# A change to a kernel

A Trainium2 kernel in raw Bass. Each change is traced through the code before it is run; then its result is given, and at the end why.

## The inputs

From the reference program:

~~~python
D_MODEL = 1024
BATCH = 1
SEQ = 256
DEPTH = 1
CHUNK = 64
D_MIX = D_MODEL
D_LRU = D_MIX // 2
D_SGU = D_MIX - D_LRU
LRU_HEADS = 8
LRU_HEAD_DIM = D_LRU // LRU_HEADS
CONV_WIDTH = 4
LRU_C = 8.0
SGU_HEADS = 8
SGU_HEAD_DIM = D_SGU // SGU_HEADS
SGU_BLOCK = 128
N_GROUPS = 4
EXPERTS_PER_GROUP = 8
N_EXPERTS = N_GROUPS * EXPERTS_PER_GROUP
TOP_K = 2
D_EXPERT = D_MODEL // 2
MOE_BLOCK = 512
EPS = 1e-6
DEPTH_2 = 2
HEAD_DIM = 64
A_HEADS = 8
B_HEADS = 4
C_HEADS = 4
A_WIDTH = A_HEADS * HEAD_DIM
B_WIDTH = B_HEADS * HEAD_DIM
C_WIDTH = C_HEADS * HEAD_DIM
MIX_WIDTH = A_WIDTH + B_WIDTH + C_WIDTH
MOBA_BLOCK = 256
MOBA_TOPK = 3
MOBA_QCHUNK = 128
RET_CHUNK = 256
MLSTM_CHUNK = 128
PAD_MULT = 256
CONV_K = 4
RMS_EPS = 1e-6
HEAD_NORM_EPS = 1e-5
ROPE_BASE = 10000.0
SPLIT_SIZES = [A_WIDTH] * 4 + [B_WIDTH] * 4 + [C_WIDTH] * 5 + [C_HEADS, C_HEADS]
N_IN = sum(SPLIT_SIZES)
_drawn_inputs = setup_inputs
def setup_inputs(seed=0):
    out = dict(first_inputs(seed))
    for name, value in second_inputs(seed + 1).items():
        if name != "x":
            out[name + "_2"] = value
    return out
def setup_inputs(seed=0):
    import zlib
    import numpy as np
    out = dict(_drawn_inputs(seed))
    spreads = {}
    factors = {'norm1_g': 2.972,
     'conv_b': 2.888,
     'gate_a_b': 44.829,
     'gate_i_b': 32.68,
     'sgu_ln_g': 14.647,
     'sgu_ln_b': 7.894,
     'sgu_b': 8.0,
     'norm2_g': 3.75,
     'router_group_b': 8.0,
     'router_expert_b': 23.737,
     'final_g': 10.508,
     'conv_b_2': 6.296,
     'ret_norm_w_2': 110.163,
     'mlstm_norm_w_2': 100.754,
     'final_norm_w_2': 24.297}
    for name, (base, spread) in spreads.items():
        noise = np.random.default_rng([zlib.crc32(name.encode()), seed]).standard_normal(out[name].shape)
        drawn = base * np.exp(spread * noise) if base else spread * noise
        out[name] = __import__('jax').numpy.asarray(drawn.astype(out[name].dtype))
    for name, factor in factors.items():
        out[name] = (out[name] * factor).astype(out[name].dtype)
    return out
~~~

## The kernel

This version passes the check below. Parts that the changes do not touch are left out, as marked.

~~~python
from contextlib import ExitStack
import numpy as np
import concourse.bass as bass
from concourse import mybir
F32 = mybir.dt.float32
F32R = mybir.dt.float32r
ALU = mybir.AluOpType
ACT = mybir.ActivationFunctionType
AX = mybir.AxisListType.X
T = 256
NS = 8
CAP = 64
NE = 32
NP = NE // 2
# ... lines 15 to 21 stand in the diff
NCOLS = _at
CONST = {}
_at = 0
for _n, _w in (("ident", 128), ("ones", 128), ("one", 256), ("iota", 64), ("low", 128), ("iotam", 32), ("bd", 128), ("negd", 384),
               ("mneg", 256), ("decay", 1024), ("cos", 256), ("sin", 256), ("selm", 512)):
    CONST[_n] = (_at, _w)
    _at += _w
NCONST = _at
# ... lines 30 to 41 stand in the diff
def build(nc, p, out):
    pe, act, dve, pool, sp = nc.tensor, nc.scalar, nc.vector, nc.gpsimd, nc.sync
    with ExitStack() as ctx:
# ... lines 45 to 48 left out
        bank = [ctx.enter_context(nc.psum_tensor(f"bank{i}", [128, 512], F32)) for i in range(8)]
        def overlay(**shapes):
            with ExitStack() as side:
                return [side.enter_context(nc.sbuf_tensor(n, [128, *shape], F32)) for n, shape in shapes.items()]
# ... lines 53 to 65 left out
        _, rMh = overlay(gapX1=(768,), rMh=(384,))
# ... lines 67 to 70 left out
        late, X3, rs, spare, rt, rows, yT, X2 = overlay(late=(NCONST - EARLY,), X3=(3, 256), rs=(T,), spare=(2 * T,), rt=(T,), rows=(1024,), yT=(8, T),
                                                 X2=(3, 384))
        _, rMl = overlay(gap_rMl=(NCONST - EARLY + 768 + 768 + 256 + 1024 + 2048 + 768,), rMl=(384,))
        (more,) = overlay(more=(2, 4096))
        sb("both", NCONST - EARLY + 768 + 768 + 256 + 1024 + 2048 + 1152)
        (ring,) = overlay(ring=(NS - 2, 4096))
        raw0, _, raw1, _, raw2, _, raw3, _, HH, HL, YH, YL = overlay(
# ... lines 78 to 83 stand in the diff
            return cols[:, COLS[name][0] + i:COLS[name][0] + i + n]
        def con(name, a=0, n=None):
            at, w = CONST[name]
            src, at = (cst, at) if at < EARLY else (late, at - EARLY)
            return src[:, at + a:at + (w if n is None else a + n)]
        def v3(a, j):
            return a.rearrange("p (j n) -> p j n", j=j)
# ... lines 91 to 96 left out
        ident = con("ident")
# ... lines 98 to 110 left out
        turns_of = [[n for n in range(len(stream)) if slot_of[n] == i] for i in range(NS)]
# ... lines 112 to 114 left out
        ASIDE, SOONER = 18, 26
        s_aside, s_sooner = sem("s_aside"), sem("s_sooner")
# ... lines 117 to 134 stand in the diff
                return (s_aside if n == ASIDE else s_sooner), 32
            if half and n in HALVED:
# ... lines 137 to 142 left out
        s_spl, s_proj, s_fill, s_xp, s_cv, s_conv, s_gv, s_ln, s_lnroot, s_sig, s_a, s_aa, s_lru = (
            sem("s_" + n) for n in ("spl", "proj", "fill", "xp", "cv", "conv", "gv", "ln", "lnroot", "sig", "a", "aa", "lru"))
# ... lines 145 to 147 left out
        s_pm, s_pick, s_pwT, s_pg, s_pwt, s_gath, s_xg0, s_xg1, s_up, s_silu, s_mul, s_acT, s_aT, s_down, s_ygh, s_ygl, s_sct, s_add = (
            sem("s_" + n) for n in ("pm", "pick", "pwT", "pg", "pwt", "gath", "xg0", "xg1", "up", "silu", "mul", "acT", "aT",
                                    "down", "ygh", "ygl", "sct", "add"))
        s_hi, s_lo, s_hh, s_hl, s_unit, s_sqx, s_sqy, s_st2, s_rt2, s_rs, s_rcT, s_xs = (
            sem("s_" + n) for n in ("hi", "lo", "hh", "hl", "unit", "sqx", "sqy", "st2", "rt2", "rs", "rcT", "xs"))
        s_cp, s_cc0, s_cc, s_cg, s_gate, s_gabs, s_bcv, s_av, s_br, s_rope, s_ropp, s_aq, s_ak, s_gm, s_gs, s_cgs = (
# ... lines 154 to 156 left out
        s_gcT, s_gc, s_em, s_mM, s_mW, s_mE, s_mS, s_mX, s_mO, s_den, s_yc = (
# ... lines 158 to 194 left out
        def freed(n, half=1):
            if n in ADA:
                i = ADA.index(n)
                return (s_fma, 8 * (i - 3)) if i in ROWS else (s_mod, i + 1 if i < 4 else i - 5)
            if n in W_IN:
                return s_proj, (2, 4, 10, 12)[W_IN.index(n)]
            if n in W_OUT:
                return s_proj, (16, 19)[W_OUT.index(n)]
            q, r = divmod(n - 18, 6)
            return (s_up, 4 * q + 1 + 2 * (r // 2) + half) if r < 4 else (s_down, 2 * q + 1 + half)
# ... lines 205 to 252 left out
        def modulate_pe(i, rows=range(8)):
# ... lines 254 to 547 left out
        def log1p_dve(x, y, z, w, signal, at):
            dve.tensor_scalar(z, x, 2.0, None, ALU.add).then_inc(signal, 1)
            yield
            dve.wait_ge(signal, at + 1)
            dve.reciprocal(w, z).then_inc(signal, 1)
            yield
            dve.wait_ge(signal, at + 2)
            dve.tensor_tensor(y, x, w, ALU.mult).then_inc(signal, 1)
            yield
            dve.wait_ge(signal, at + 3)
            dve.tensor_tensor(z, y, y, ALU.mult).then_inc(signal, 1)
            yield
            dve.wait_ge(signal, at + 4)
            dve.tensor_scalar(w, z, 1 / 17, None, ALU.mult).then_inc(signal, 1)
            for i, d in enumerate((15, 13, 11, 9, 7, 5, 3)):
                yield
                dve.wait_ge(signal, at + 5 + i)
                dve.scalar_tensor_tensor(w, w, 1 / d, z, ALU.add, ALU.mult).then_inc(signal, 1)
            yield
            dve.wait_ge(signal, at + 12)
            dve.scalar_tensor_tensor(y, w, 1.0, y, ALU.add, ALU.mult).then_inc(signal, 1)
            yield
            dve.wait_ge(signal, at + 13)
            dve.tensor_scalar(y, y, 2.0, None, ALU.mult).then_inc(signal, 1)
            yield
# ... lines 573 to 582 left out
            dve.tensor_tensor(gw, col("fg", 0, 8), col("nw2", 0, 8), ALU.mult).then_inc(s_gw, 1)
# ... lines 584 to 586 left out
                dve.tensor_scalar(crep[:, k, :], con("one", 0, 32), cs[:, k:k + 1], None, ALU.mult).then_inc(s_gw, 1)
            dve.memset(sums[:, :, 0], 1 / 1024).then_inc(s_gw, 1)
            dve.scalar_tensor_tensor(sums[:, :, 1], col("fg", 0, 8), 1 / 1024, col("fg", 0, 8), ALU.mult, ALU.mult).then_inc(s_gw, 1)
# ... lines 590 to 679 left out
            dve.scalar_tensor_tensor(s1, modc[:, 32:40], 1.0, col("g2n", 0, 8), ALU.add, ALU.mult).then_inc(s_s1, 1)
# ... lines 681 to 1102 left out
        def second_block():
            cp = v3(scr[:, 0:1040], 4)
            cc = v3(scr[:, 1040:2064], 4)
            cg, co, bg = (v3(scr[:, 2064 + 512 * i:2576 + 512 * i], 2) for i in range(3))
# ... lines 1107 to 1109 left out
            br, bt, tmp4 = (v3(scr[:, 8736 + 1024 * i:9760 + 1024 * i], 4) for i in range(3))
            squares = v3(scr[:, 3600:5648], 8)
# ... lines 1112 to 1119 stand in the diff
            yr, yrT = flat(br[:, 0:2, :]), br[:, 2:4, :]
            squared = (flat(co), flat(tmp4[:, 0:2, :]))
# ... lines 1122 to 1131 left out
            RCOL, RS = (5, 10), (7, 12)
# ... lines 1133 to 1147 left out
                return bank[(7, 6)[i]][:, 0:260].rearrange("p (h d) -> p h d", h=4)
            def take(chain, n):
# ... lines 1150 to 1166 stand in the diff
                if whole(l, u, k):
                    return unit_arrival(u)
                for n, (m, v, i) in enumerate(PIECES):
                    at, c = rows_of(v, i)
                    if (m, v) == (l, u) and at <= k < at + c:
                        return s_lo, n + 1
            def pieces_up_to(l, u, i):
                l, u = (l, u) if u < NU else (l + 1, u - NU)
                return max([n + 1 for n, (m, v, x) in enumerate(PIECES) if m < l or (m, v) == (l, u) and x <= i], default=0)
# ... lines 1176 to 1182 stand in the diff
                return (X1[:, 2, :], X2[:, 2, :], X1[:, 0, :], X1[:, 1, :])[h]
            def a_bank(h):
                return bank[(0, 1, 2, 6)[h % 4]]
            taken = {"high": 0, "low": 0}
            def high(l, u, i=3):
                for N in range(taken["high"], pieces_up_to(l, u, i)):
                    U, (src, hi, _) = split_of(N)
                    act.wait_ge(*unit_arrival(U))
                    if ahead(U):
                        act.wait_ge(s_unit, U - 3)
                    act.activation(part(hi), src, ACT.Copy).then_inc(s_hi, 1)
                    taken["high"] = N + 1
            def low(l, u, i=3):
                for N in range(taken["low"], pieces_up_to(l, u, i)):
                    _, (src, hi, lo) = split_of(N)
                    dve.wait_ge(s_hi, N + 1)
                    dve.tensor_tensor(part(lo), src, hi, ALU.subtract).then_inc(s_lo, 1)
                    taken["low"] = N + 1
# ... lines 1201 to 1239 left out
            def again(signal):
# ... lines 1241 to 1246 left out
                for k in range(8):
# ... lines 1248 to 1254 stand in the diff
                        for a in range(4):
# ... lines 1256 to 1258 left out
                sp.wait_ge(s_unit, 2 * NU - 2)
# ... lines 1260 to 1266 left out
            def second_pe():
                def start(l, u):
                    free = {8: (s_bcv, 5 * l + 2), 9: (s_br, 2 * l + 1), 10: (s_br, 2 * l + 2),
                            11: (s_aq, 2 * l + 1), 12: (s_ak, 2 * l + 1), 13: (s_av, 2 * l + 1), 14: (s_av, 2 * l + 2),
                            15: (s_aq, 2 * l + 2), 16: (s_ak, 2 * l + 2), 17: (s_cg, l + 1), 18: (s_gm, 4 * l + 2),
                            19: (s_gm, 4 * l + 3), 20: (s_gm, 4 * l + 4), 21: (s_xo, 4 * l + 1)}
                    if l:
# ... lines 1274 to 1288 stand in the diff
                                         start=first, stop=last, skip_group_check=True)
                    for a, (x, y) in enumerate(((wh, hi), (wh, lo), (wl, hi))):
                        t = pe.matmul(ps[:, T * j:T * j + T], part(x[:, k, 128 * j:128 * j + 128]), part(y[:, k, :]), start=first and a == 0,
                                      stop=last and a == 2, skip_group_check=True)
                    return t
# ... lines 1294 to 1316 stand in the diff
                        if k % 4 == 0:
                            pe.wait_ge(*made(l, u, k))
                            pe.wait_ge(*made(l, u + 1, k))
                        wl, wh = (halves[:, at:at + 2, x, T * k:T * k + T] for x in range(2))
# ... lines 1321 to 1324 left out
                        if k == 7:
                            t.then_inc(s_unit, 2)
                        yield
                def out_by_token(u, order, halves_of, ready):
                    at = (NU + u) % 4
                    ps = {j: start(1, u + j) for j in halves_of}
                    for i, k in enumerate(order):
                        if halves_of[0] == 0:
                            pe.wait_ge(*ready(k))
                            if i % 4 == 0:
                                pe.wait_ge(*made(1, u, k))
                                pe.wait_ge(*made(1, u + 1, k))
                        wl, wh = (halves[:, at:at + 2, x, T * k:T * k + T] for x in range(2))
# ... lines 1338 to 1342 left out
                def pair(l, u, order, piece, ready):
                    ps = [start(l, u), start(l, u + 1)]
                    for i, k in enumerate(order):
                        pe.wait_ge(*ready(k))
                        for x in range(2):
# ... lines 1348 to 1351 left out
                            if i == 7:
                                t.then_inc(s_unit, 1)
# ... lines 1354 to 1368 left out
                def spread_pe(value, half):
                    pe.wait_ge(s_rs, value)
# ... lines 1371 to 1377 stand in the diff
                def spread_row(ps, chosen, high, low):
                    pe.matmul(ps, part(chosen), part(high[0:4, 0:T]), start=True, stop=False)
                    return pe.matmul(ps, part(chosen), part(low[0:4, 0:T]), start=False, stop=True)
                def m_rows(l, j):
                    if j:
# ... lines 1383 to 1389 stand in the diff
                def m_scores(l, j):
                    if j:
                        pe.wait_ge(s_mX, 4 * l + 2)
                    else:
                        pe.wait_ge(s_cc, 4 * l + 4)
                        if l == 0:
                            pe.wait_ge(s_gm, 1)
# ... lines 1397 to 1484 left out
                for l in range(2):
                    both = pair(l, 0, range(8), 2, h_ready(l))
# ... lines 1487 to 1491 left out
                    else:
                        take(both, 6)
                        pe.wait_ge(s_gw, 11)
                        for k in range(8):
                            pe.wait_ge(s_sqx, 8 + k // 2 + 1)
                            t = sum_squares(bank[7], k, sums[:, k, :])
                            if k == 1:
                                take(both, 1)
                        t.then_inc(s_st2, 1)
# ... lines 1501 to 1511 stand in the diff
                    tile(l, 6, 0)
# ... lines 1513 to 1566 left out
                    else:
                        both = pair(l, U_OUT, late, 4, y_ready(l))
# ... lines 1569 to 1573 left out
            def second_act():
# ... lines 1575 to 1577 left out
                def conv(l, j):
                    act.wait_ge(s_cp, 2 * l + j // 2 + 1)
                    act.activation(cc[:, j, :], cp[:, j, 3:3 + T], ACT.Identity, bias=col("cb2", 4 * l + j),
                                   scale=col("cw2", 16 * l + 12 + j)).then_inc(s_cc0, 1)
                def conv_silu(l, j):
# ... lines 1583 to 1590 stand in the diff
                    act.wait_ge(s_unit, NU * l + u + 2)
                    act.wait_ge(s_rs, RCOL[l])
                    for i in range(2):
# ... lines 1594 to 1603 stand in the diff
                    act.activation(em(l), gc(l, 8, 8), ACT.Exp, scale=-1.0).then_inc(s_em, 1)
                def m_exp(l, h):
                    for i, (a, z) in enumerate(((0, 256), (256, 384))):
# ... lines 1607 to 1624 left out
                def norm_weights(l, r):
                    act.wait_ge(s_nT, 2 * l + r + 1)
                    for c in range(2):
                        t = act.activation((ymT, yrT)[r][:, c, :], bank[6 + r][:, T * c:T * c + T], ACT.Copy,
                                           scale=col(("mn", "rn")[r], 2 * l + c))
# ... lines 1630 to 1646 left out
                def gate(l, name):
                    n = ("bg", "ag0", "ag1").index(name)
                    dst = (bg, ag[:, 0:2, :], ag[:, 2:4, :])[n]
                    act.wait_ge(s_gm, 4 * l + n + 2)
# ... lines 1651 to 1654 left out
                def y_high(l, n):
                    k = (6, 4, 0, 2)[n]
                    act.wait_ge(*((s_yn, 2 * l + 1), (s_yn, 2 * l + 2), (s_yg, 2 * l + 1), (s_yg, 2 * l + 2))[n])
                    if l and n == 0:
# ... lines 1659 to 1670 stand in the diff
                    else:
                        act.wait_ge(s_xo, 4)
# ... lines 1673 to 1687 stand in the diff
                    high(l, 7)
                    row_halves(l)
                    for j in range(4):
# ... lines 1691 to 1745 left out
                    for i in range(4):
                        if l:
# ... lines 1748 to 1751 left out
                            if f:
                                act.wait_ge(s_rs, 14)
                                act.wait_ge(s_sqy, 5 + i)
                                act.activation(root[:, j:j + 1], sums2[:, j, 1:2], ACT.Sqrt, bias=rest[:, j:j + 1],
                                               scale=1 / 1024).then_inc(s_rt2, 1)
# ... lines 1757 to 1765 left out
            def second_pool():
                def rope(l, i):
# ... lines 1768 to 1770 left out
                    pool.tensor_tensor(tmp4[:, a, :], br[:, a + 1, :], con("sin"), ALU.mult).then_inc(s_ropp, 1)
                    pool.tensor_tensor(tmp4[:, a + 1, :], br[:, a + 1, :], con("cos"), ALU.mult).then_inc(s_ropp, 1)
# ... lines 1773 to 1775 left out
            def second_dve():
                def scaled(l, u, dst, signal):
                    U = NU * l + u
                    dve.wait_ge(s_unit, U + 1)
                    dve.tensor_tensor(dst, v3(unit_bank(l, u)[:, :], 2), rs[:, :].unsqueeze(1).broadcast_to([128, 2, T]), ALU.mult).then_inc(signal, 1)
                def taps(l, j):
                    for i, tap in enumerate((2, 1, 0)):
# ... lines 1783 to 1786 left out
                        dve.scalar_tensor_tensor(cc[:, j, :], cp[:, j, tap:tap + T], col("cw2", 16 * l + 4 * tap + j), cc[:, j, :],
# ... lines 1788 to 1825 stand in the diff
                    a, c = 2 * i, 8 * l + 4 * i
                    dve.wait_ge(s_br, 2 * l + i + 1)
                    dve.tensor_tensor(bt[:, a, :], br[:, a, :], con("cos"), ALU.mult).then_inc(s_rope, 1)
                    dve.tensor_tensor(bt[:, a + 1, :], br[:, a, :], con("sin"), ALU.mult).then_inc(s_rope, 1)
# ... lines 1830 to 1832 left out
                    dve.tensor_tensor(bt[:, a, :], bt[:, a, :], tmp4[:, a, :], ALU.subtract).then_inc(s_rope, 1)
# ... lines 1834 to 1837 left out
                def m_log(l, h):
                    ps = bank[2][:, T * (h % 2):T * (h % 2) + T]
# ... lines 1840 to 1843 left out
                    dve.scalar_tensor_tensor(X1[:, h % 2, 0:256], ps, -1.0, con("mneg"), ALU.mult, ALU.add).then_inc(s_mW, 1)
# ... lines 1845 to 1937 left out
                    dve.scalar_tensor_tensor(xT[:, k, :], xT[:, k, :], col("fg", k), rstd[:, :], ALU.mult, ALU.mult).then_inc(s_xs, 1)
# ... lines 1939 to 1945 left out
                def scale(l):
# ... lines 1947 to 1954 left out
                    else:
                        dve.wait_ge(s_rt2, 1)
                        dve.reciprocal(first, root).then_inc(s_rs, 1)
                        dve.wait_ge(s_rs, 1)
                        dve.tensor_tensor(mean, first, first, ALU.mult).then_inc(s_rs, 1)
                        dve.wait_ge(s_rs, 2)
                        dve.tensor_tensor(mean, mean, bank[7][:, 1:4:2], ALU.mult).then_inc(s_rs, 1)
                        yield
                        dve.wait_ge(s_rt2, 2)
                        dve.reciprocal(rcol, root).then_inc(s_rs, 1)
                        dve.wait_ge(s_rs, 4)
                        dve.tensor_tensor(rcol, rcol, first, ALU.mult).then_inc(s_rs, 1)
# ... lines 1967 to 1973 left out
                        dve.tensor_copy(rstd[:, :], bank[6][:, T:2 * T]).then_inc(s_rs, 1)
                        yield
# ... lines 1976 to 1982 stand in the diff
                def residual(l, i):
                    U = NU * l + U_OUT + i
                    dve.wait_ge(s_unit, U + 1)
# ... lines 1986 to 1992 left out
                def residual_tok(i):
                    j, f = i % 2, i // 2
                    dve.wait_ge(s_unit, (NU + 20, NU + 20, NU + 21, NU + 22)[i])
                    if i == 0:
                        dve.wait_ge(s_tok, MOVED)
                    at = xtok[:, j, 512 * f:512 * f + 512]
                    dve.tensor_tensor(at, unit_bank(1, U_OUT + (0, 1, 2, 3)[i])[:, :], at, ALU.add).then_inc(s_xo, 1)
# ... lines 2000 to 2006 left out
                def rest_tok(j):
                    dve.wait_ge(s_sqy, 5 + j)
                    dve.tensor_scalar(rest[:, j:j + 1], sums2[:, j, 0:1], 1 / 1024, 1e-6, ALU.mult, ALU.add).then_inc(s_rs, 1)
                def scale_tok(j):
                    dve.wait_ge(s_rt2, 4 + j)
                    dve.reciprocal(rcol[:, j:j + 1], root[:, j:j + 1]).then_inc(s_rs, 1)
                    dve.wait_ge(s_rs, 15 + j)
                    dve.wait_ge(s_xs, 11 + j)
                    dve.tensor_scalar(ytok[:, j, 512:1024], ytok[:, j, 512:1024], rcol[:, j:j + 1], None, ALU.mult).then_inc(s_od, 1)
# ... lines 2016 to 2019 left out
                    dve.tensor_tensor(squares[:, 0:2, :], squares[:, 0:2, :], squares[:, 2 * i:2 * i + 2, :], ALU.add).then_inc(s_sqx, 1)
# ... lines 2021 to 2067 stand in the diff
                    values_center(l)
                    m_weigh(l, 0)
# ... lines 2070 to 2181 left out
            e.wait_ge(s_pos, 4)
# ... lines 2183 to 2190 stand in the diff
        for U in (4, 5):
            sp.dma_start(unit_place(U), unit_source(U)).then_inc(unit_signal(U), 16)
        sp.wait_ge(*freed(max(turns_of[6])))
# ... lines 2194 to 2232 left out
    return np.ascontiguousarray(np.concatenate([t[n] for n in CONST], 1))
def kernel(**inputs):
    import concourse.bacc as bacc
    from concourse.bass_utils import run_bass_kernel_spmd
# ... lines 2237 to 2252 stand in the diff
        d = np.zeros((128, 4, 128), np.float32)
# ... lines 2254 to 2265 left out
    def halves(a):
        return [a + 64 * h + d for s in (0, 32) for h in range(4) for d in range(s, s + 32)]
    order = (list(range(0, 1536)) + halves(2048) + halves(2304) + list(range(3072, 3584)) + list(range(2560, 2816))
# ... lines 2269 to 2276 stand in the diff
            rows = w.shape[0] // 128
            a[:, 0:rows * n] = w[:, at:at + n].reshape(rows, 128, n).transpose(1, 0, 2).reshape(128, rows * n)
        return piled
# ... lines 2280 to 2283 left out
    arrays = {
        "x": i["x"][0].T.reshape(8, 128, 256).transpose(1, 0, 2), "cols": np.concatenate([parts[n] for n in COLS], 1),
        "cst": constants(), "b1": b1, "rows": np.broadcast_to(row, (128, 1024)), "rw": rw,
        "ada_w": loads(mixed(i["ada_w"][0]), even(12)), "w_in": loads(i["w_in"][0], even(4)), "w_out": loads(i["w_out"][0], even(2)),
        "expert_w1": np.concatenate([loads(w, even(1)) for w in i["expert_w1"][0]]),
# ... lines 2289 to 2295 stand in the diff
    arrays = {f"in_{n}": np.ascontiguousarray(a) for n, a in arrays.items()}
# ... lines 2297 to 2302 left out
~~~

## The check

Each version is built for the chip and then run in the instruction-level simulator with its race detector on. The run must end, and the outputs must be finite and agree with the reference within bounds. A version can fail by a data race, a semaphore race, a deadlock, NaN or inf, wrong values, a read of memory that it has not written, or a refusal by the build. The simulator fills memory that was never written with NaN and refuses most reads of bytes that still belong to an earlier tile.

## Change 1, to the kernel above

~~~diff
--- before.py
+++ after.py
@@ -15,7 +15,7 @@
 COLS = {}
 _at = 0
 for _n, _w in (("c", 8), ("ada_b", 48), ("g1n", 8), ("cw", 16), ("cb", 4), ("gab", 4), ("gib", 4), ("lam", 4),
-               ("g2n", 8), ("fg", 8), ("nw2", 16), ("cw2", 32), ("cb2", 8), ("gbi", 2), ("gbf", 2), ("rn", 4),
+               ("g2n", 8), ("fg", 8), ("nw2", 16), ("cw2", 32), ("cb2", 8), ("gb", 16), ("rn", 4),
                ("mn", 4), ("fn", 8)):
     COLS[_n] = (_at, _w)
     _at += _w
@@ -30,12 +30,13 @@
 EARLY = CONST["bd"][0]
 FEW = CONST["one"][0] + 32
 MOD = (0, 1, 2, 3, 4, 5, 8, 9, 6, 7, 10, 11)
-UNITS = (2048, 2304, 4352, 3840, 2560, 2816, 1536, 1792, 0, 512, 1024, 1280, 256, 768, 4096, 3584, 3072, 3328)
-U_CQK, U_ROWS, U_CO, U_BV, U_BR, U_AQ, U_AK, U_AV, U_AQ1, U_AK1, U_CG, U_BG, U_AG, U_OUT, NU = (
-    0, 2, 3, 4, 6, 8, 9, 10, 12, 13, 14, 15, 16, 18, 22)
+UNITS = (2048, 2304, None, None, 2560, 2816, 1536, 1792, 0, 512, 1024, 1280, 256, 768, 4096, 3584, 3072, 3328)
+U_CQK, U_CO, U_BV, U_BR, U_AQ, U_AK, U_AV, U_AQ1, U_AK1, U_CG, U_BG, U_AG, U_OUT, NU = (
+    0, 2, 4, 6, 8, 9, 10, 12, 13, 14, 15, 16, 18, 22)
+CO_AT, GATES_AT, GATED = 3840, 4352, T + 8
 BY_TOKEN = (U_BV, U_BV + 1, U_AV, U_AV + 1)
 PIECES = [(l, u, i) for l in range(2) for u, i in
-          [(u, i) for i in range(0 if l else 1, 4) for u in (0, 1)] + [(U_ROWS, 0)]
+          [(u, i) for i in range(0 if l else 1, 4) for u in (0, 1)]
           + [(U_CO, 0), (U_CO, 1)]
           + [(u, i) for v in range(4, NU, 2) for u, i in ([(v, 0), (v + 1, 0), (v, 1), (v + 1, 1)] if v in BY_TOKEN or v >= U_OUT
                                                           else [(v, 0), (v, 1), (v + 1, 0), (v + 1, 1)])]]
@@ -78,6 +79,7 @@
             raw0=(2048,), gap0=(2048,), raw1=(2048,), gap1=(2048,), raw2=(2048,), gap2=(2048,), raw3=(2048,), gap3=(2048,),
             HH=(8, T), HL=(8, T), YH=(8, T), YL=(8, T))
         (halves,) = overlay(halves=(4, 2, 2048))
+        (wide,) = overlay(wide=(2, 8192))
         _, early0, early1 = overlay(held=(10 * 2048,), early0=(2048,), early1=(2048,))
         raw, hi4, lo4 = (raw0, raw1, raw2, raw3), [halves[:, i, 1, :] for i in range(4)], [halves[:, i, 0, :] for i in range(4)]
         def col(name, i=0, n=1):
@@ -117,18 +119,25 @@
         s_more = {i: sem(f"s_more{i}") for i in sorted({slot_of[n] for n in HALVED})}
         def ahead(U):
             return U % NU in (4, 5)
+        def two_places(U):
+            return halves[:, U % 4:U % 4 + 2, :, :].rearrange("p i x n -> p (i x n)")
+        def loaded(U):
+            return not ahead(U) and U % NU != U_CO + 1
         def unit_place(U):
             if ahead(U):
                 return (early0, early1)[U % NU - 4][:, :]
-            return raw[U % 4][:, 0:1024 if U % NU == U_ROWS else 2048]
+            if U % NU == U_CO:
+                return wide[:, U % 4 // 2, 0:8 * GATED]
+            return raw[U % 4][:, :]
         def unit_source(U):
-            return p["units"][U // NU, U % NU][:, 0:1024 if U % NU == U_ROWS else 2048]
+            l, u = divmod(U, NU)
+            return p["gated"][l] if u == U_CO else p["units"][l, u - 2 if u > U_CO else u]
         def unit_signal(U):
             return s_ahead[U % NU - 4] if ahead(U) else s_ring[U % 4]
         def unit_arrival(U):
             if ahead(U):
                 return unit_signal(U), 16 * (U // NU + 1)
-            return unit_signal(U), 16 * (len([n for n in turns_of[U % 4] if n != SOONER]) + sum(not ahead(x) for x in range(U % 4, U + 1, 4)))
+            return unit_signal(U), 16 * (len([n for n in turns_of[U % 4] if n != SOONER]) + sum(loaded(x) for x in range(U % 4, U + 1, 4)))
         def arrival(n, half=0):
             i = slot_of[n]
             if not half and n in (ASIDE, SOONER):
@@ -1112,8 +1121,8 @@
             root, first, mean, rcol = (small[:, a:a + 2] for a in (314, 316, 318, 312))
             spread = v3(rt[:, :], 2)
             X1f, X2f = flat(X1[:, :, :]), flat(X2[:, :, :])
-            ri, rf, ra, re = X2f[0:4, 0:T], X2f[0:4, T:2 * T], X2f[0:4, 2 * T:3 * T], X1f[0:4, 0:T]
-            rw_, rv = rows[0:4, 384:640], rows[0:4, 640:896]
+            zt = v3(X2f[:, 0:128], 2)
+            ra, re, rw_, rv = (v3(X2f[:, 128 + 8 * i:136 + 8 * i], 2) for i in range(4))
             rB, rg, rM = [X3[0:4, i, :] for i in range(3)]
             stab = X3[32:36, 1, :]
             ym, ymT = scr[:, 0:512], v3(scr[:, 512:1024], 2)
@@ -1150,17 +1159,20 @@
                 for _ in range(n):
                     next(chain, None)
             def rows_of(u, i):
-                if u == U_ROWS:
-                    return 0, 8
                 if u < 2:
                     return 2 * i, 2
                 return (4 - 4 * i, 4) if u >= U_OUT else (4 * i, 4)
+            def gated_halves(l):
+                both = two_places(NU * l + U_CO)
+                return [v3(both[:, a:a + 8 * GATED], 8) for a in (0, 4096)]
             def split_of(n):
                 l, u, i = PIECES[n]
                 U = NU * l + u
                 k, c = rows_of(u, i)
-                w = 128 if u == U_ROWS else T
-                return U, [v3(x[:, 0:8 * w], 8)[:, k:k + c, :] for x in (unit_place(U), hi4[U % 4], lo4[U % 4])]
+                if u == U_CO:
+                    lo, hi = gated_halves(l)
+                    return U, [x[:, k:k + c, :] for x in (v3(unit_place(U), 8), hi, lo)]
+                return U, [v3(x, 8)[:, k:k + c, :] for x in (unit_place(U), hi4[U % 4], lo4[U % 4])]
             def whole(l, u, k):
                 return l == 0 and u < 2 and k < 2
             def made(l, u, k):
@@ -1176,7 +1188,7 @@
             def unit_bank(l, u):
                 if u < 3 and l:
                     return bank[u]
-                return bank[{0: 3, 1: 4, 2: 5, 3: 0, 4: 1}[u] if u < 5 and not l else 3 + u % 3]
+                return bank[{0: 3, 1: 4, 2: 2, 3: 0, 4: 1}[u] if u < 5 and not l else 3 + u % 3]
             def r_bank(h):
                 return bank[(7, 0, 1, 2)[h]]
             def r_decayed(h):
@@ -1248,7 +1260,9 @@
                     low_of(0, k)
             def second_sp():
                 for U in range(6, 2 * NU):
-                    sp.wait_ge(s_unit, NU if ahead(U) else U - 3)
+                    if U % NU == U_CO + 1:
+                        continue
+                    sp.wait_ge(s_unit, NU if ahead(U) else U - 2 if U % NU in (U_CO, U_CO + 4) else U - 3)
                     sp.dma_start(unit_place(U), unit_source(U)).then_inc(unit_signal(U), 16)
                     if MOVING <= U < MOVING + 8:
                         sp.wait_ge(s_turn, 16)
@@ -1274,15 +1288,13 @@
                         free |= {0: (s_aXT, 5), 1: (s_aXT, 6), 2: (s_aXT, 7), 3: (s_xo, 4), 4: (s_xo, 2), 5: (s_xo, 3),
                                  6: (s_gm, 5), 7: (s_bcv, 6)}
                     else:
-                        free |= {3: (s_add, 8), 4: (s_add, 8), 5: (s_gate, 2), 6: (s_cp, 1), 7: (s_cp, 2)}
+                        free |= {2: (s_add, 8), 3: (s_add, 8), 4: (s_add, 8), 6: (s_cp, 1), 7: (s_cp, 2)}
                     if u in free:
                         pe.wait_ge(*free[u])
                     return unit_bank(l, u)
                 def products(l, u, j, k, ps, first, last):
                     U = NU * l + u
                     wh, wl = v3(hi4[U % 4][:, :], 8), v3(lo4[U % 4][:, :], 8)
-                    if u == U_ROWS:
-                        wh, wl = v3(hi4[U % 4][:, 0:1024], 8), v3(lo4[U % 4][:, 0:1024], 8)
                     hi, lo = (YH, YL) if u >= U_OUT else (HH, HL)
                     if whole(l, u, k):
                         return pe.matmul(ps[:, T * j:T * j + T], v3(raw[U % 4][:, :], 8)[:, k, 128 * j:128 * j + 128], yT[:, k, :],
@@ -1294,23 +1306,26 @@
                 def tile(l, u, j, order=tuple(range(8)), apart=None):
                     ps = apart or (start(l, u) if j == 0 else unit_bank(l, u))
                     for i, k in enumerate(order):
-                        if j == 0 and i % 4 == 0 and (u != U_ROWS or i == 0):
+                        if j == 0 and i % 4 == 0:
                             pe.wait_ge(*made(l, u, k))
                         t = products(l, u, j, k, ps, i == 0, i == 7)
-                    if j == 1 or u == U_ROWS:
+                    if j == 1:
                         t.then_inc(s_unit, 1)
-                def tile_by_token(l, u, j):
-                    U = NU * l + u
-                    ps = (start(l, u) if j == 0 else unit_bank(l, u))[:, T * j:T * j + T]
-                    wl, wh = v3(lo4[U % 4][:, :], 8), v3(hi4[U % 4][:, :], 8)
+                def gated_by_token(l, j):
+                    ps = start(l, U_CO + j)[:, 0:GATED]
+                    wl, wh = gated_halves(l)
                     for k in range(8):
                         if j == 0 and k % 4 == 0:
-                            pe.wait_ge(*made(l, u, k))
+                            pe.wait_ge(*made(l, U_CO, k))
                         for a, (x, y) in enumerate(((HH, wh), (HH, wl), (HL, wh))):
                             t = pe.matmul(ps, part(x[:, k, 128 * j:128 * j + 128]), part(y[:, k, :]), start=k == 0 and a == 0,
-                                          stop=k == 7 and a == 2, skip_group_check=True)
-                    if j == 1:
-                        t.then_inc(s_unit, 1)
+                                          stop=k == 7 and a == 2)
+                    t.then_inc(s_unit, 1)
+                def turn_gates(l):
+                    pe.wait_ge(s_gate, 22 * l + 17)
+                    for j in range(2):
+                        t = pe.transpose(bank[2][0:36, T + 128 * j:T + 128 * j + 128], zt[:, j, 0:36], ident)
+                    t.then_inc(s_gcT, 1)
                 def by_token(l, u):
                     ps, at = [start(l, u), start(l, u + 1)], (NU * l + u) % 4
                     for k in range(8):
@@ -1371,7 +1386,8 @@
                     pe.matmul(bank[6][:, T * half:T * half + T], con("one", 0, 128), rt[:, :], start=True, stop=True).then_inc(s_rcT, 1)
                 def stabilisers(l):
                     pe.wait_ge(s_late, 16)
-                    pe.wait_ge(s_gate, 24 * l + 23)
+                    pe.wait_ge(s_gate, 22 * l + 21)
+                    pe.wait_ge(s_gm, 4 * l + 1)
                     for j in range(2):
                         t = pe.transpose(bank[2][:, 64 * j:64 * j + 36], X3[0:36, 1, 128 * j:128 * j + 128], ident[0:36, 0:36])
                     t.then_inc(s_gcT, 1)
@@ -1383,7 +1399,7 @@
                         pe.wait_ge(s_mW, 8 * l + 4)
                     else:
                         pe.wait_ge(s_gc, l + 1)
-                        pe.wait_ge(s_gate, 24 * l + 24)
+                        pe.wait_ge(s_gate, 22 * l + 22)
                     for x in range(2):
                         h = 2 * j + x
                         spread_row(bank[2][:, T * x:T * x + T], selm[0:4, 128 * h:128 * h + 128], rMh, rMl).then_inc(s_mM, 1)
@@ -1501,11 +1517,11 @@
                         take(both, 1)
                     spread_pe(11 if l else 6, 0)
                     pe.wait_ge(s_hl, 8 * l + 8)
-                    tile(l, 2, 0)
-                    tile_by_token(l, U_CO, 0)
-                    tile_by_token(l, U_CO, 1)
+                    gated_by_token(l, 0)
+                    gated_by_token(l, 1)
                     values = by_token(l, U_BV)
                     take(values, 6)
+                    turn_gates(l)
                     if l == 0:
                         spread_pe(8, 1)
                     take(values, 2)
@@ -1583,8 +1599,8 @@
                     act.wait_ge(s_tap[j], 3 * l + 3)
                     act.activation(cc[:, j, :], cc[:, j, :], ACT.Silu).then_inc(s_cc, 1)
                 def gate_start(l):
-                    act.wait_ge(s_gate, 24 * l + 4)
-                    act.activation(ra, rf, ACT.Abs).then_inc(s_gabs, 1)
+                    act.wait_ge(s_gate, 22 * l + 2)
+                    act.activation(ra, zt[:, :, 32:36], ACT.Abs).then_inc(s_gabs, 1)
                     act.wait_ge(s_gabs, 3 * l + 1)
                     act.activation(re, ra, ACT.Exp, scale=-1.0).then_inc(s_gabs, 1)
                 def by_token(l, dst, u, signal):
@@ -1594,10 +1610,10 @@
                         act.activation(dst[:, i], unit_bank(l, u + i)[:, :] if u == U_AV else v3(unit_bank(l, u + i)[:, :], 8), ACT.Copy,
                                        scale=rcol[:, i:i + 1]).then_inc(signal, 1)
                 def gate_by_token(l):
-                    act.wait_ge(s_unit, NU * l + U_CO + 1)
                     act.wait_ge(s_rs, RCOL[l])
                     for i in range(2):
-                        t = act.activation(co[:, i, :], unit_bank(l, U_CO)[:, T * i:T * i + T], ACT.Sigmoid, scale=rcol[:, i:i + 1])
+                        act.wait_ge(s_unit, NU * l + U_CO + 1 + i)
+                        t = act.activation(co[:, i, :], unit_bank(l, U_CO + i)[:, 0:T], ACT.Sigmoid, scale=rcol[:, i:i + 1])
                     t.then_inc(s_gm, 1)
                 def stab_exp(l):
                     act.wait_ge(s_gc, l + 1)
@@ -1659,12 +1675,12 @@
                         act.wait_ge(s_unit, NU)
                     act.activation(part(flat(YH[:, k:k + 2, :])), flat(yT[:, k:k + 2, :]), ACT.Copy).then_inc(s_yh, 1)
                 def row_halves(l):
-                    act.wait_ge(s_gate, 24 * l + 22)
+                    act.wait_ge(s_gate, 22 * l + 20)
                     act.activation(part(rMh[0:4, 0:T]), rM, ACT.Copy).then_inc(s_gabs, 1)
                 root_table()
                 for l in range(2):
                     if l == 0:
-                        high(l, 3)
+                        high(l, 2)
                         scale_root(bank[7][:, 0:4:2], s_st2, 1)
                         scale_root(mean, s_rs, 3)
                         high(l, 5)
@@ -1673,15 +1689,15 @@
                         act.activation(squares[:, 6:8, :], xT[:, 6:8, :], ACT.Square).then_inc(s_sqy, 1)
                         x_high(1, 6)
                         x_high(1, 7)
-                        high(l, 2)
+                        high(l, 2, 0)
                         scale_root(bank[6][:, 0:2], s_st2, 2)
                         high(l, 5)
+                    for j in range(4):
+                        conv(l, j)
                     gate_start(l)
                     if l == 0:
                         act.wait_ge(s_late, 16)
                         act.activation(part(selm[0:4, :]), con("selm")[0:4, :], ACT.Copy)
-                    for j in range(4):
-                        conv(l, j)
                     high(l, 6)
                     gate_by_token(l)
                     by_token(l, bcv[:, :, :, 0:64], U_BV, s_bcv)
@@ -1788,38 +1804,36 @@
                                                  ALU.mult, ALU.add).then_inc(s_tap[j], 1)
                         yield
                 def gate_chain(l):
-                    g, U = 24 * l, NU * l + U_ROWS
-                    dve.wait_ge(s_unit, U + 1)
-                    dve.tensor_tensor(ri, unit_bank(l, U_ROWS)[0:4, 0:T], rs[0:4, :], ALU.mult).then_inc(s_gate, 1)
-                    dve.tensor_tensor(rf, unit_bank(l, U_ROWS)[32:36, 0:T], rs[32:36, :], ALU.mult).then_inc(s_gate, 1)
-                    yield
-                    dve.wait_ge(s_gate, g + 2)
-                    dve.tensor_scalar(ri, ri, col("gbi", l)[0:4, :], None, ALU.add).then_inc(s_gate, 1)
-                    dve.tensor_scalar(rf, rf, col("gbf", l)[0:4, :], None, ALU.add).then_inc(s_gate, 1)
+                    g, turned_gates = 22 * l, bank[2][:, T:2 * T]
+                    dve.wait_ge(s_rs, RCOL[l])
+                    for j in range(2):
+                        dve.wait_ge(s_unit, NU * l + U_CO + 1 + j)
+                        dve.scalar_tensor_tensor(v3(zt[:, j, :], 2)[:, :, 0:4], v3(unit_bank(l, U_CO + j)[:, T:GATED], 2), rcol[:, j:j + 1],
+                                                 v3(col("gb", 8 * l, 8), 2), ALU.mult, ALU.add).then_inc(s_gate, 1)
                     yield
                     dve.wait_ge(s_gabs, 3 * l + 2)
-                    for _ in log1p_dve(re, ra, rw_, rv, s_gate, g + 4):
+                    for _ in log1p_dve(re, ra, rw_, rv, s_gate, g + 2):
                         yield
+                    dve.wait_ge(s_gate, g + 16)
+                    dve.scalar_tensor_tensor(zt[:, :, 32:36], zt[:, :, 32:36], 0.0, ra, ALU.min, ALU.subtract).then_inc(s_gate, 1)
+                    yield
+                    dve.wait_ge(s_gcT, 2 * l + 1)
+                    dve.tensor_tensor_scan(rB, con("one")[32:36, :], turned_gates[32:36, :], 0.0, ALU.mult, ALU.add).then_inc(s_gate, 1)
+                    yield
                     dve.wait_ge(s_gate, g + 18)
-                    dve.scalar_tensor_tensor(rf, rf, 0.0, ra, ALU.min, ALU.subtract).then_inc(s_gate, 1)
+                    dve.tensor_tensor(rg, turned_gates[0:4, :], rB, ALU.subtract).then_inc(s_gate, 1)
                     yield
                     dve.wait_ge(s_gate, g + 19)
-                    dve.tensor_tensor_scan(rB, con("one")[0:4, :], rf, 0.0, ALU.mult, ALU.add).then_inc(s_gate, 1)
+                    dve.tensor_tensor_scan(rM, rg, rg, 0.0, ALU.max, ALU.max).then_inc(s_gate, 1)
                     yield
                     dve.wait_ge(s_gate, g + 20)
-                    dve.tensor_tensor(rg, ri, rB, ALU.subtract).then_inc(s_gate, 1)
-                    yield
-                    dve.wait_ge(s_gate, g + 21)
-                    dve.tensor_tensor_scan(rM, rg, rg, 0.0, ALU.max, ALU.max).then_inc(s_gate, 1)
-                    yield
-                    dve.wait_ge(s_gate, g + 22)
                     dve.tensor_tensor(stab, rB, rM, ALU.add).then_inc(s_gate, 1)
                     yield
                 def row_lows(l):
                     dve.wait_ge(s_gabs, 3 * l + 3)
                     dve.tensor_tensor(part(rMl[0:4, 0:T]), rM, rMh[0:4, 0:T], ALU.subtract).then_inc(s_gate, 1)
                 def gate_columns(l):
-                    dve.wait_ge(s_gcT, l + 1)
+                    dve.wait_ge(s_gcT, 2 * l + 2)
                     dve.tensor_copy(gc(l, 0, 16).rearrange("p (i j h) -> p i j h", i=2, j=2),
                                     bank[2][:, 0:128].rearrange("p (j i h) -> p i j h", j=2, i=2)[:, :, :, 0:4]).then_inc(s_gc, 1)
                 def rope(l, i):
@@ -1976,7 +1990,7 @@
                 def conv_in(l, u):
                     U = NU * l + u
                     dve.wait_ge(s_rs, RS[l])
-                    dve.wait_ge(s_fill, l + 7)
+                    dve.wait_ge(s_fill, l + 8)
                     dve.wait_ge(s_unit, U + 1)
                     dve.tensor_tensor(cp[:, 2 * u:2 * u + 2, 3:3 + T], v3(unit_bank(l, u)[:, :], 2), rs[:, :].unsqueeze(1).broadcast_to([128, 2, T]),
                                       ALU.mult).then_inc(s_cp, 1)
@@ -2021,47 +2035,43 @@
                 dve.wait_ge(s_sct, 4 * NP)
                 dve.memset(bcv[:, :, 4:8, 64:65], 1.0).then_inc(s_fill, 1)
                 dve.memset(X3[0:36, 1, :], 0.0).then_inc(s_fill, 1)
+                dve.memset(zt, 0.0).then_inc(s_fill, 1)
                 for k in range(0, 8, 2):
                     dve.tensor_tensor(squares[:, k:k + 2, :], xT[:, k:k + 2, :], xT[:, k:k + 2, :], ALU.mult).then_inc(s_sqx, 1)
                 for l in range(2):
                     one = scale(l)
                     if l == 0:
-                        low(l, 3)
+                        low(l, 2)
                         take(one, 3)
                     else:
+                        low(l, 2, 0)
+                        take(one, 1)
                         low(l, 2)
-                        take(one, 1)
-                        low(l, 3)
                         turn_squares()
                         take(one, 1)
                     chain = gate_chain(l)
                     conv_in(l, 0)
                     conv_in(l, 1)
-                    low(l, 4, 0)
-                    take(chain, 2)
                     low(l, 4)
                     take(one, 1)
-                    low(l, 5, 0)
+                    low(l, 5)
+                    take(chain, 1)
                     tap = [taps(l, j) for j in range(4)]
-                    take(chain, 2)
-                    low(l, 5)
-                    for j in range(2):
+                    for j in range(4):
+                        take(tap[j], 1)
+                    for j in range(4):
                         take(chain, 3)
                         take(tap[j], 1)
                     low(l, 6, 0)
-                    for j in range(2, 4):
-                        take(chain, 3)
-                        take(tap[j], 1)
+                    take(chain, 3)
                     low(l, 6)
-                    take(chain, 9)
                     take(one, 1)
                     for j in range(4):
                         take(tap[j], 1)
+                        take(chain, 1)
                     row_lows(l)
                     gate_columns(l)
                     low(l, 7)
-                    for j in range(4):
-                        take(tap[j], 1)
                     m_log(l, 0)
                     m_log(l, 1)
                     scaled(l, U_BR, br[:, 0:2, :], s_br)
@@ -2183,8 +2193,11 @@
         length = nc.values_load(longest[0:1, 0:1], min_val=0, max_val=T)
         experts_sp(2, NP)
         for U in range(4):
+            if U == U_CO + 1:
+                continue
             sp.wait_ge(*freed(max(turns_of[U])))
-            if U == 2:
+            if U == U_CO:
+                sp.wait_ge(*freed(max(turns_of[U + 1])))
                 sp.wait_ge(s_sct, 4 * NP)
             sp.dma_start(unit_place(U), unit_source(U)).then_inc(unit_signal(U), 16)
         sp.wait_ge(*freed(max(turns_of[5])))
@@ -2237,16 +2250,13 @@
     i = {n: np.asarray(a) for n, a in inputs.items()}
     def columns(a, k):
         return a.reshape(k, 128).T
-    gb = np.zeros((2, 2, 128), np.float32)
-    gb[:, 0, 0:4] = i["gate_bias_2"][:, 0:4]
-    gb[:, 1, 0:4] = i["gate_bias_2"][:, 4:8]
     parts = {
         "c": columns(i["c"], 8), "ada_b": columns(i["ada_b"], 48)[:, [8 * a + 2 * q + r for q in range(4) for a in (1, 0) for r in range(2)]
                                                                    + list(range(16, 48))], "g1n": columns(i["norm1_g"], 8),
         "cw": columns(i["conv_w"], 16), "cb": columns(i["conv_b"], 4), "gab": columns(i["gate_a_b"], 4),
         "gib": columns(i["gate_i_b"], 4), "lam": columns(i["lru_lambda"], 4), "g2n": columns(i["norm2_g"], 8),
         "fg": columns(i["final_g"], 8), "nw2": columns(i["norm_w_2"], 16), "cw2": columns(i["conv_w_2"], 32),
-        "cb2": columns(i["conv_b_2"], 8), "gbi": gb[:, 0].T, "gbf": gb[:, 1].T, "rn": columns(i["ret_norm_w_2"], 4),
+        "cb2": columns(i["conv_b_2"], 8), "gb": np.broadcast_to(i["gate_bias_2"].reshape(1, 16), (128, 16)), "rn": columns(i["ret_norm_w_2"], 4),
         "mn": columns(i["mlstm_norm_w_2"], 4), "fn": columns(i["final_norm_w_2"], 8),
     }
     def diagonal(w):
@@ -2269,8 +2279,7 @@
              + list(range(3584, 3840)) + list(range(1536, 2048)) + list(range(2816, 3072)) + list(range(3840, 4096))
              + list(range(4096, 4360)))
     w_in_2 = i["w_in_2"][:, :, order]
-    none = np.zeros((2, 1024, 92), np.float32)
-    w_in_2 = np.concatenate([w_in_2[:, :, 0:4356], none[:, :, 0:28], w_in_2[:, :, 4356:4360], none], 2)
+    gated = np.concatenate([w_in_2[:, :, CO_AT:CO_AT + T], w_in_2[:, :, GATES_AT:GATES_AT + 8]], 2)
     def loads(w, cuts):
         piled = np.zeros((len(cuts), 128, w.shape[0] // 128 * max(n for _, n in cuts)), np.float32)
         for a, (at, n) in zip(piled, cuts):
@@ -2289,7 +2298,8 @@
         "expert_w3": np.concatenate([loads(w, even(1)) for w in i["expert_w3"][0]]),
         "expert_w2": np.stack([loads(w, even(2)).transpose(1, 0, 2).reshape(128, 4096) for w in i["expert_w2"][0]]),
         "fnr": np.broadcast_to(i["final_norm_w_2"].reshape(1, 1024), (128, 1024)),
-        "units": np.stack([np.concatenate([loads(a, [(at, 128 if u == U_ROWS else T) for u, at in enumerate(UNITS)]),
+        "gated": np.concatenate([loads(w, [(0, GATED)]) for w in gated]),
+        "units": np.stack([np.concatenate([loads(a, [(at, T) for at in UNITS if at is not None]),
                                            loads(b, [(T * u, T) for u in range(4)])]) for a, b in zip(w_in_2, i["w_out_2"])]),
     }
     nc = bacc.Bacc("TRN2", target_bir_lowering=False, num_devices=1)
~~~

### Trace

1. The diff, in order:
- `COLS`: `gbi`, `gbf` become `gb` (16 columns).
- `UNITS`: U_ROWS goes, and U_CO covers units 2 and 3. `PIECES` loses one piece per layer.
- `wide` overlay (2, 8192). `two_places`, `loaded`, `unit_place`, `unit_source`, `unit_arrival` change.
- `zt`, `ra`, `re`, `rw_`, `rv` move into X2, on 128 partitions.
- `split_of` and `gated_halves` use the two places. `unit_bank(0,2)` moves from bank 5 to bank 2.
- `second_sp` skips U=3+22l and waits U-2 at units 2 and 6. `start` frees change.
- PE: `gated_by_token` and `turn_gates` are new; `stabilisers` and `m_rows` get new counts.
- ACT: `gate_start`, `gate_by_token` and the order change.
- DVE: `gate_chain`, `conv_in`, a memset of `zt` and the order change.
- Load loop and host arrays `gated`, `units`, `gb`.

2. Layout. `ring` and `halves` start at one base. Place i holds lo/raw at 4096i and hi at 4096i+2048. For U=2, `two_places` is floats 8192:16384, lo is 8192:10304 and hi is 12288:14400. `wide[:, 2 % 4 // 2, 0:2112]` starts at 8192, the same bytes as lo. For U=24, 24%4=0 gives `wide[:, 0]`, again equal to lo. HH starts at 16384, so nothing is hit. The overlay is 16384 floats inside a 24576-float region, so no space is added. `gated_halves` returns (lo, hi); `split_of` yields (src, hi, lo) and `gated_by_token` unpacks `wl, wh`. These agree.

3. Are both places free? At U=2 SP waits `freed(max(turns_of[2]))` and then `turns_of[U + 1]`, so slots 2 and 3 are free; ACT's hi write into place 3 follows the arrival. U=24 waits s_unit 22, so units 20 and 21 (places 0, 1) are finished. U=6 waits 4 and U=7 waits 4, so units 2 and 3 are finished. U=28 and U=29 both wait 26, as needed. U=26 and U=27 load into early0/early1; `act.wait_ge(s_unit, U - 3)` gives 23 and 24, freeing places 2 and 3 from units 22 and 23.

4. Arrival counts. Place 3: x=3 is not loaded, so U=7 waits for the earlier turns plus one DMA, which is what SP issues. Place 1 skips x=25 likewise. U=24 is loaded on s_ring[0]. The `continue` in `second_sp` also skips the MOVING block for U=25. MOVING is left out, so whether 25 falls in its window cannot be settled here.

5. Pieces. (U_CO,0) and (U_CO,1) take rows 0:4 and 4:8. `made(l, U_CO, k)` at k=0 and 4 finds each. The matmul is 264 columns, 1056 bytes, inside a 2 KiB bank, one group with one start.

6. s_gate. The two bias operations bring it to g+2. `log1p_dve` increments 5 + 7 + 2 = 14 times, to g+16. The min is g+17, scan 18, rg 19, rM 20, stab 21, `row_lows` 22. Waits: `turn_gates` 17, `row_halves` 20, `stabilisers` 21, `m_rows` 22, with a layer stride of 22. All match.

7. Generator steps: one for the bias, 14 for log1p, five after, so 20. The takes are 1 + 12 + 3 + 4 = 20. After 16 the chain has passed g+17, and the last four give scan, rg, rM, stab before `row_lows`. Taps take 1+1+1 per j, for three taps.

8. Could `turn_gates` deadlock? It waits g+17, behind `low(l, 6, 0)`, hence ACT's `high(l, 6)` and U=6's DMA, which waits s_unit 4. PE issued units 2 and 3 first. ACT passes `conv` (s_cp precedes it on DVE) and `gate_start` at g+2. PE's `spread_pe(8, 1)` now stands behind `turn_gates`; the DVE `take(one, 1)` after `low(l, 6)` comes after g+17 is issued, so no cycle. Taps on DVE need `conv`, which ACT now issues before `gate_start`. No cycle there either.

9. `zt` is X2f[:, 0:128] as (2, 64). i gates go to 0:4 and f gates to 32:36. The source is `[:, T:GATED]` as (2, 4) and the bias (2, 4): shapes agree. The transpose in is 128x36, out is 36x128 at bank 2 columns 256:384 and 384:512. Columns 4:32 come from the memset in layer 0; in layer 1 they hold earlier X2 scratch and reach only partitions 4 to 31, which nobody reads. The memset is the 7th s_fill, hence the shift from 7 to 8, and `conv_in` waits `l + 8` before the chain writes `zt`. X2's first 512 floats overlap `more`, but the memset stands after `dve.wait_ge(s_sct, 4 * NP)`.

10. Operands. The scan reads `con("one")[32:36, :]` and PSUM [32:36], both starting at partition 32, one from PSUM, output at 0. rg reads PSUM [0:4] and rB at 0. Is `one` loaded with ones on partitions 32:36? Its constructor is left out; `con("one", 0, 128)` is a 128-partition stationary operand in `spread_pe` and sums a spread column, which needs ones there for the first 128 columns. Only the other 128 columns rest on the unseen constructor.

11. Banks. Layer 0: unit 2 in bank 2, 3 in 0, 4 in 1, 5 in 5. Bank 5 took unit 2 without an entry in `free` before, and its new first use is later. Bank 2 waits s_add 8; its previous reader is left out, though this is the same threshold as banks 0 and 1. Layer 1: unit 3 is in bank 3, and unit 6 reuses it after s_gm 5. Does that cover DVE's read of columns 256:264? ACT passes `act.wait_ge(s_gate, 22 * l + 2)` before its s_gm increment, so yes.

12. Bank 2 again. `turn_gates` overwrites columns 256:264 after g+17, so after DVE read them. ACT's sigmoid reads columns 0:256 of the same bank, and nothing orders it against the transpose: `turn_gates` has no s_gm wait. The bytes are disjoint, so no value is lost to overwriting. The Trainium skill's PSUM page says two engines on one bank and quadrant at once collide even at different columns, so on silicon this is a hazard. DVE's scan has the same exposure. ACT needs only the rest of `high(l, 6)` before its read, while DVE still has `low(l, 6, 0)` and three chain operations; overlap is possible, not certain. `m_rows` likewise signals each half of bank 2 separately, which suggests half-bank handoff, but `m_log`'s wait is left out. `stabilisers`, which does overlap columns 0:100, waits `s_gm, 4 * l + 1`.

13. s_gcT rises twice per layer; scan waits 2l+1, `gate_columns` 2l+2. Correct.

14. Host. In `order`, position 3840 holds original 3840 and position 4352 holds 4352, so `gated` is 256 + 8 columns in i, f order, as `gate_bias_2`. `units` has 16+4 loads; u=4 maps to 2 and u=21 to 19. `p["gated"][l]` is 128x2112, like `wide`'s slice.

15. Weighing. Counts, places, shapes and layout close. The remaining risks are the unordered same-bank access of step 12, possible only in time and on disjoint bytes, and the unseen MOVING window. The riskiest byte-level new access is hi of U_CO in the neighbouring place, closed by `sp.wait_ge(*freed(max(turns_of[U + 1])))` and the U-2 wait. The forecast is a pass, with a bank conflict as the main alternative.

Verdict before the run: it passes the check (chance of passing: 69 in 100).

### Result

The version failed with a data race.

~~~text
PsumBankConflict: PSUM bank conflict (core 0): PE WRITE(bank2) and the earlier Activation READ(bank2) both use PSUM bank 2, partitions 0-31, and nothing orders them: the earlier instruction is Activation instruction #232 and engine PE is only synchronized with Activation instructions through #230.
Prior Instruction I-6600 : ACT Activation wait:S[s_unit]>=3 out=[dt.float32@scr_set+2576:[[11808, 128], [1, 256]]] in=[dt.float32@bank2_set:[[512, 128], [1, 256]], 0, dt.float32@small_set+312:[[320, 128], [1, 1]], 0] func=ActivationFunctionType.Sigmoid 
Current Instruction I-4511 :  PE Matmult wait:S[s_gate]>=17 out=[dt.float32@bank2_set+256:[[512, 36], [1, 128]]] in=[dt.float32@cst_set:[[736, 128], [1, 128]], dt.float32@X2_set:[[1152, 128], [1, 36]]] start_tensor_calc=True stop_tensor_calc=True is_transpose=True tile_size=(128, 64) tile_position=(0, 0) 
~~~

## Trying a fix

Step 12 found this. Current I-4511 is the `turn_gates` transpose into bank2+256, waiting only `s_gate` 17; prior I-6600, Activation #232, is the bank-2 sigmoid, while PE knows Activation only through #230. A repair must order both sigmoids before the transpose: `s_gm` at `4 * l + 1` does.

~~~diff
--- before.py
+++ after.py
@@ -1324,4 +1324,5 @@
                 def turn_gates(l):
                     pe.wait_ge(s_gate, 22 * l + 17)
+                    pe.wait_ge(s_gm, 4 * l + 1)
                     for j in range(2):
                         t = pe.transpose(bank[2][0:36, T + 128 * j:T + 128 * j + 128], zt[:, j, 0:36], ident)
~~~

The increment sits on the second sigmoid, so it covers #232 too. That sigmoid needs only units 2 and 3, which PE issued earlier, and `RCOL`, which the gate chain needs anyway, so no cycle appears. DVE's bias reads precede the sigmoids through `gate_start`, and its scan now follows them through `s_gcT`. No count moves. The remaining risk is a second fault behind this one: later users of X2, the MOVING window, or bank 2 in layer 1. Chance of passing: 77 in 100.

The patched version passed the check.

The run confirms that the patch closes the reported pair; the patched version was not run on a chip. It cures the fault and keeps the change. The forecast's "needs only units 2 and 3" is false: `high(l, 6)` stands ahead on ACT, and in layer 0 U=6's DMA waits for `s_unit` 4, still without a cycle. The try's "must order both sigmoids" asks too much: only the first sigmoid reads bank 2, and the second, which carries the increment, reads another bank, so the transpose also loses any overlap with that one. The same wait in `stabilisers` is now redundant.

## Why change 1 failed

The rule comes from the Trainium skill's PSUM page: accesses to one bank and quadrant by two engines need an order, even at different columns. Before the change the output gate's unit sat in bank 0 in layer 0 and bank 3 in layer 1, and no `turn_gates` existed. A chip would be harmed whenever the accesses overlap: the page gives a collision error and wrong reads. Whether they overlap in time is not run.

The trace in hindsight. Step 12 named the exact pair and the missing `s_gm` wait, then called overlap "possible, not certain". Step 15 set it aside as "possible only in time and on disjoint bytes". It was assumed that low overlap odds and separate columns would satisfy the check, which asks for an ordering. The printed waits already decided it: by them `s_gate` 17 depends on nothing that follows the sigmoids, and no printed PE wait for `s_gm` at `4 * l + 1` comes before `turn_gates` in its layer; the one in `stabilisers` comes later.

Step 12 also used the half-bank signals of `m_rows` as a suggestion of safety, though the wait of `m_log` is left out; that supports nothing.

Its second hazard, DVE's scan of bank 2 against the sigmoid, was by the printed waits also an unordered pair in the failing version, though the message reports only the transpose. The patched version lacks it: the scan waits for `s_gcT`, which PE raises only after the `s_gm` wait. Step 4's open question about `MOVING` did not surface in the passing run.

To carry over. When a change adds or moves an access to a PSUM bank that several engines use, list every access to that bank and quadrant and find the wait ordering each cross-engine pair, whatever columns they use. The check refused the pair here for the missing order alone, so such a pair is not a timing risk to be weighed.
